# A change to a kernel

A Trainium2 kernel in raw Bass. Each change is traced through the code before it is run; then its result is given, and at the end why.

## The inputs

From the reference program:

~~~python
D_MODEL = 1024
BATCH = 1
SEQ = 512
DEPTH = 2
N_MIXERS = 2
SSM_GROUP = 16
SSM_GROUPS = D_MODEL // SSM_GROUP
SSM_STATE = 64
CONV_WIDTH = 3
FFN_HIDDEN = ((8 * D_MODEL + 3 * 256 - 1) // (3 * 256)) * 256
N_SSM_LAYERS = (DEPTH + 1) // 2
N_CONV_LAYERS = DEPTH // 2
RMS_EPS = 1e-6
DT_MIN = 1e-3
DT_MAX = 1e-1
N_ATTN_LAYERS = (DEPTH + 1) // 2
N_HGRN_LAYERS = DEPTH // 2
ATTN_HEAD_DIM = 64
ATTN_HEADS = D_MODEL // ATTN_HEAD_DIM
DILATED_PATTERNS = ((128, 1), (512, 4), (2048, 16))
N_GROUPS = len(DILATED_PATTERNS)
ROPE_THETA = 10000.0
HGRN_EXPAND = 128
HGRN_HEADS = D_MODEL // HGRN_EXPAND
HGRN_DK = HGRN_EXPAND
HGRN_DV = D_MODEL // HGRN_HEADS
HGRN_CHUNK = 64
D_FF = 4 * D_MODEL
LN_EPS = 1e-5
DEEPNORM_ALPHA = (2 * DEPTH) ** 0.25
DEEPNORM_BETA = (8 * DEPTH) ** -0.25
F32 = jnp.float32
_drawn_inputs = setup_inputs
def setup_inputs(seed=0):
    out = dict(first_inputs(seed))
    for name, value in second_inputs(seed + 1).items():
        if name != "x":
            out[name + "_2"] = value
    return out
def setup_inputs(seed=0):
    import zlib
    import numpy as np
    out = dict(_drawn_inputs(seed))
    spreads = {}
    factors = {'norm1_g': 4.498,
     'norm2_g': 6.319,
     'b_ada': 2.91,
     'ssm_a_re': 64.0,
     'ssm_a_im': 47.384,
     'ssm_log_step': 55.64,
     'ssm_b_re': 64.0,
     'ssm_b_im': 64.0,
     'ssm_c_re': 64.0,
     'ssm_c_im': 64.0,
     'final_g': 2.819,
     'hgrn_norm_g_2': 24.077,
     'lb_logits_2': 8.0}
    for name, (base, spread) in spreads.items():
        noise = np.random.default_rng([zlib.crc32(name.encode()), seed]).standard_normal(out[name].shape)
        drawn = base * np.exp(spread * noise) if base else spread * noise
        out[name] = __import__('jax').numpy.asarray(drawn.astype(out[name].dtype))
    for name, factor in factors.items():
        out[name] = (out[name] * factor).astype(out[name].dtype)
    return out
~~~

## The kernel

This version passes the check below. Parts that the changes do not touch are left out, as marked.

~~~python
import itertools
import math
from contextlib import ExitStack
import numpy as np
from concourse import mybir
from concourse.alu_op_type import AluOpType as ALU
F32 = mybir.dt.float32
F32R = mybir.dt.float32r
BF16 = mybir.dt.bfloat16
I32 = mybir.dt.int32
ACT = mybir.ActivationFunctionType
AX = mybir.AxisListType
P = 128
D = 1024
T = 512
KT = D // P
HALF = 4 * 512
# ... lines 18 to 20 left out
CL = 8
NC_S5 = T // CL
ALPHA = 4 ** 0.25
# ... lines 24 to 30 stand in the diff
P_FFN_A = P_SSM + 4
P_CONV = P_FFN_A + 17
P_CONVO = P_CONV + 8
P_FFN_B = P_CONVO + 2
P_ATTN = P_FFN_B + 17
P_ATTNO = P_ATTN + 24
P_FFN_C = P_ATTNO + 2
P_HGRN = P_FFN_C + 16
P_HGRNO = P_HGRN + 10
P_FFN_D = P_HGRNO + 2
N_PAIRS = P_FFN_D + 16
def hgrn_parts(un):
    p = P_HGRN
# ... lines 44 to 54 left out
def half(h):
    return slice(h * H2, (h + 1) * H2)
def first_halved(n):
    return 6 if n == 1 else 4
def tiles_done(n, k, h):
    f = first_halved(n)
    before = 0 if n == 1 else 10 + 12 * (n - 2)
    return before + (k + 1 if k < f else f + h * (KT - f) + k - f + 1)
# ... lines 63 to 66 left out
    before = 0 if n == 1 else 7 + 9 * (n - 2)
# ... lines 68 to 70 left out
def normed_done(n, k, h):
    return 16 * (n - 1) + 8 * h + k + 1
def norm_bank(n, h):
    return 4 * ((LAST[n] + 1 + h) % 2)
def half_width(p):
    if P_CONV <= p < P_CONVO:
        return (4 * 384, 4 * 384)
    if P_ATTN <= p < P_ATTNO:
        return (4 * 384, 4 * 384)
    if P_HGRN <= p < P_HGRNO:
        return (2048, 2048) if p in (P_HGRN, P_HGRNO - 1) else (1024, 1024)
    if p in (P_FFN_A + 15, P_FFN_A + 16, P_FFN_B + 15, P_FFN_B + 16):
        return (2048, 1024)
    return (2048, 2048)
def build(nc, xT, xU, cT, cC, adap, adaw, bada, norms, s5a, s5bc, s5d, wstream, convw, lnp, hgn, lbl,
          rot, masks, hmask, consts, jsel, gsel, out):
    with ExitStack() as ctx:
        masks = masks.bitcast(BF16)
        def sem(name):
            return ctx.enter_context(nc.semaphore(name))
# ... lines 91 to 114 stand in the diff
        Ft = sb("Ft", [P, 2, 2, 4, 8, 16], c=s5)
        etmp = sb("etmp", [P, 2, 8, 4, 16], c=s5)
        ftmp = sb("ftmp", [P, 2, 4, 8, 16], c=s5)
# ... lines 118 to 123 stand in the diff
        prmi = sb("prmi", [P, 32], I32, c=s5)
        XU = sb("XU", [P, 64, NC_S5], c=s5)
        BC = sb("BC", [P, 4, 32, 16], c=s5)
        RHO = sb("RHO", [P, 32, NC_S5], c=s5)
        CS = sb("CS", [P, 2, 32, NC_S5], c=s5)
        bada_s = sb("bada_s", [P, 48], c=s5)
        cs = sb("cs", [P, KT], c=s5)
        csb = sb("csb", [P, KT, 32], c=s5)
        arow = sb("arow", [P, T], c=s5)
        PH = sb("PH", [P, 7, 32], c=s5)
        SH = sb("SH", [P, 7, 32], c=s5)
        ct = sb("ct", [P, 2 * T], c=s5)
# ... lines 136 to 141 stand in the diff
        AB_f = sb("AB_f", [P, 2, KT], c=s5)
        FT = sb("FT", [P, 2, 4, P], c=s5)
        Kf = sb("Kf", [P, 8, 64], c=s5)
        u_s = sb("u_s", [P, 2, T], c=s5)
        U_s = sb("U_s", [P, 2, 8, NC_S5], c=s5)
        rt = sb("rt", [P, 2, 4 * NC_S5], c=s5)
        Xin = sb("Xin", [P, 2, 4, NC_S5 + 1], c=s5)
        Yi = sb("Yi", [P, 8, 4, 16], c=s5)
# ... lines 150 to 155 stand in the diff
        Wl = sb("Wl", [P, 2, 2 * HALF], F32R, c=ws)
        ws.close()
        WhA, WlA, QKb = [], [], []
        for w, name in ((WhA, "WhA"), (WlA, "WlA")):
# ... lines 160 to 165 stand in the diff
        SQA = nv[:, 1, :]
        at = ExitStack()
# ... lines 168 to 173 left out
        swp = (mu, Rn)
        Pr = (nv[:, 0, :], nv[:, 1, :])
        PT = (nv[:, 2, :], sq[:, 0, :])
        V0T = sq[:, 1, :]
# ... lines 178 to 183 left out
        Hq = (HQ, sq[:, 1, :])
# ... lines 185 to 194 left out
        Hr = (Rn, HS1)
# ... lines 196 to 200 left out
        CVb = sb("CVb", [P, 2 + T], c=cv)
        adab = sb("adab", [P, 2, HALF], c=cv)
        c_act2 = sb("c_act2", [P, D], c=cv)
        bada2 = sb("bada2", [P, 80], c=cv)
        cv.close()
        consts_in = sem("consts_in")
        s5a_in, bc_in, c_in, cst_in = sem("s5a_in"), sem("bc_in"), sem("c_in"), sem("cst_in")
        land_in = [sem("land_in" + str(i)) for i in range(4)]
        ada_pe, rho_done = sem("ada_pe"), sem("rho_done")
        x_in = sem("x_in")
        xu_in = sem("xu_in")
        late_in = sem("late_in")
        raw_in = [sem("raw_in0"), sem("raw_in1")]
        ada2_in = [sem("ada2_in0"), sem("ada2_in1")]
        ada2_used, c2_in, c2_act = sem("ada2_used"), sem("c2_in"), sem("c2_act")
        split_h = sem("split_h")
        split_l = sem("split_l")
        acc_ready = sem("acc_ready")
        free_act = sem("free_act")
        free_dve = sem("free_dve")
        out_done = sem("out_done")
        v_ord = sem("v_ord")
        a_ord = sem("a_ord")
        nm_x = sem("nm_x")
# ... lines 225 to 233 left out
        nm_l = sem("nm_l")
# ... lines 235 to 254 left out
        hid_l = sem("hid_l")
        at_s = {n: sem("at_" + n) for n in (
            "swap",
            "qf",
            "swf",
            "qk",
            "v0t",
# ... lines 262 to 280 left out
        def w_high(p, h, n):
            return w_part(Wh, WhA, p, h, n)
        def w_low(p, h, n):
            return w_part(Wl, WlA, p, h, n)
# ... lines 285 to 327 left out
        HID = {"A": 0, "CV": 22, "B": 30, "C": 52, "D": 84}
        @block.sync
        def _(sp):
            sp.dma_start(S5A[:, :, :], s5a).then_inc(s5a_in, 16)
            sp.dma_start(cs[:, :], cC).then_inc(c_in, 16)
            sp.dma_start(X[:, :, :], xT).then_inc(x_in, 16)
            sp.dma_start(cst[:, 0:3 * P], consts[:, :]).then_inc(cst_in, 16)
            for a in range(2):
                sp.dma_start(raw[:, a, :], adap[a]).then_inc(raw_in[a], 16)
            sp.dma_start(BC[:, :, :, :], s5bc).then_inc(bc_in, 16)
            for i in range(4):
                sp.dma_start(ada_land[i][:, :], adap[2 + i]).then_inc(land_in[i], 16)
            for dst, src in ((BM[:, :, :], hmask[:, 4 * P + T:].rearrange("p (x n) -> p x n", x=2)), (NRM[:, :, :], norms), (bada_s[:, :], bada[:, 0:48]),
                             (S5D[:, :], s5d), (GS[:, :], gsel), (JS[:, :, :], jsel)):
                sp.dma_start(dst, src).then_inc(consts_in, 16)
            for a in range(6, N_ADA_PE):
                sp.wait_ge(ada_pe, a - 5)
                sp.dma_start(raw[:, a % 2, :], adap[a]).then_inc(raw_in[a % 2], 16)
            sp.dma_start(XU[:, :, :], xU).then_inc(xu_in, 16)
            for dst, src in ((LNP[:, :, :], lnp), (CW[:, :, :], convw), (HG[:, :], hgn), (LB[:, 0:2, :], lbl)):
                sp.dma_start(dst, src).then_inc(late_in, 16)
            def load(p, widths):
                for h in range(2):
                    if isinstance(p, int) and p == 0:
                        sp.wait_ge(ada_pe, N_ADA_PE - 1 + h)
                    else:
                        sp.wait_ge(split_l, 2 * p - 1 + h)
                    sp.dma_start(raw[:, h, 0:widths[h]], wstream[p][:, h * HALF:h * HALF + widths[h]]).then_inc(raw_in[h], 16)
            def load_run(first, end):
                with sp.Fori(0, end - first) as i:
                    load(first + i, half_width(first))
            def load_swiglu(first):
                load_run(first, first + 15)
                load(first + 15, half_width(first + 15))
                load(first + 16, half_width(first + 16))
            load(0, half_width(0))
            load_run(1, P_FFN_A)
            load_swiglu(P_FFN_A)
            load_run(P_CONV, P_CONVO)
            load_run(P_CONVO, P_FFN_B)
# ... lines 368 to 389 stand in the diff
            def norm_sums(n, h):
                ln, b, c = LN_INDEX.get(n), norm_bank(n, h), half(h)
                pe.wait_ge(nm_x, tiles_done(n, 7, h))
                pe.wait_ge(nm_sa, square_adds_done(n, 6, h))
                mm(PS[:, b, c], ones_d, SQA[:, c], start=True, stop=False)
                if ln is not None:
                    pe.wait_ge(nm_xs, 2 * ln + h + 1)
                    mm(PS[:, b + 1, c], ones_d, nv[:, 0, c], start=True, stop=False)
                    mm(PS[:, b + 1, c], ones_d, X[:, KT - 1, c], start=False, stop=True).then_inc(nm_mean, 1)
                pe.wait_ge(nm_sq, squares_done(n, 7, h))
                mm(PS[:, b, c], ones_d, sq[:, 1, c], start=False, stop=True).then_inc(nm_mm, 1)
            pe.wait_ge(cst_in, 16)
            for k in range(KT):
                pe.wait_ge(nm_sq, k + 1)
                mm(PS[:, 7, :], ones_d, sq[:, k % 2, :], start=k == 0, stop=k == KT - 1).then_inc(nm_mm, 1)
            pe.wait_ge(s5_s["cact"], 1)
            for k in range(N_ADA_PE):
                if 2 <= k < 6:
                    pe.wait_ge(land_in[k - 2], 16)
                    w = ada_land[k - 2][:, :]
                else:
                    pe.wait_ge(raw_in[k % 2], 16 if k < 2 else 32)
# ... lines 412 to 504 left out
            def wait_pair(p):
                pe.wait_ge(split_l, 2 * p + 2)
# ... lines 507 to 509 left out
            def product(p, s, kt, nt, xh, xl, by_k=False, ready=None, lead=4):
                wait_pair(p)
                w = nt * P
                def one(k, m):
# ... lines 514 to 520 left out
                    if k == kt - 1:
                        last.then_inc(acc_ready, 1 if m < nt - 1 else 5 - nt)
# ... lines 523 to 590 left out
            def last_product(p, n, kt):
                wait_pair(p)
                s = p % 2
                for h in range(2):
                    c = half(h)
                    for i, m in enumerate((0, 2, 1, 3) if n == 1 else range(4)):
# ... lines 597 to 602 left out
                        if i % 2:
                            last.then_inc(acc_ready if h else acc_half, 2 if h else 1)
# ... lines 605 to 648 left out
            def attn_tile(un, i):
                p, m = P_ATTN + 3 * un + i // 3, i % 3
                if m == 0:
                    pe.wait_ge(split_l, 2 * p + 2)
# ... lines 653 to 655 left out
                last.then_inc(acc_ready, 2 if m == 2 and i < 6 else 1)
            def attn_values(un, i):
# ... lines 658 to 667 left out
                last.then_inc(acc_ready, 2 if i == 7 else 1)
# ... lines 669 to 683 left out
            def scores(un, r):
                if r == 0:
                    pe.wait_ge(at_s["qk"], 6 * (un + 1))
                    if un == 0:
                        pe.wait_ge(late_in, 16 * 6)
                        pe.wait_ge(free_act, P_ATTN)
                        pe.wait_ge(free_dve, P_ATTN)
# ... lines 691 to 727 left out
            for un in range(8):
                if un == 0:
# ... lines 730 to 736 stand in the diff
                                last = attn_k_half(m, k, h)
                                if h == 1 and k == KT - 1:
                                    last.then_inc(acc_ready, 2 if m == 2 else 1)
# ... lines 740 to 752 left out
            p = P_ATTNO
            filler = iter([(m, k) for m in range(4) for k in range(KT - 1)])
            def out_part(m, k):
                c0 = (k // 4) * HALF + (k % 4) * 512 + m * P
# ... lines 757 to 775 left out
            for m in range(4):
                out_part(m, KT - 1).then_inc(acc_ready, 1)
            last_product(P_ATTNO + 1, 5, KT)
            sq_relu(P_FFN_C, 5, "C")
            def hg_tile(part, m, bank, ks, inc=0):
# ... lines 781 to 788 left out
                if inc:
                    last.then_inc(acc_ready, inc)
            def hg_values(part, r, bank, inc=0):
# ... lines 792 to 800 left out
                if inc:
                    last.then_inc(acc_ready, inc)
# ... lines 803 to 839 left out
            def hg_mean(un, h):
                pe.wait_ge(hg_s["sq"], 2 * un + h + 1)
                mm(PS[:, HO[un][h] + 1, :], ones_h, sq[:, h, :], start=True, stop=True).then_inc(hg_s["ms"], 1)
            def hg_core(un, fill):
# ... lines 844 to 851 left out
                hg_out(un, 1)
                hg_mean(un, 0)
# ... lines 854 to 860 stand in the diff
                hg_values(hgrn_parts(0)[2], r, 6, 4 if r == 3 else 0)
            def unit_fill(un):
                fp, qp, vp = hgrn_parts(un)
                def fill(i):
                    if i == 0:
                        pe.wait_ge(split_l, 2 * vp[0] + 2)
# ... lines 867 to 869 left out
                    elif i == 4:
                        pe.wait_ge(split_l, 2 * fp[0] + 2)
                        pe.wait_ge(hg_s["st"], 2 * un)
                        hg_tile(fp, 0, 0, range(4))
                    else:
                        hg_tile(fp, 0, 0, range(4, KT), 1)
                        hg_tile(fp, 1, 1, range(KT), 3)
                        pe.wait_ge(split_l, 2 * qp[0] + 2)
# ... lines 878 to 882 left out
            def last_fill(i):
                fp, qp, vp = hgrn_parts(3)
                if i == 0:
                    pe.wait_ge(split_l, 2 * fp[0] + 2)
# ... lines 887 to 889 left out
                elif i == 4:
                    pe.wait_ge(split_l, 2 * qp[0] + 2)
# ... lines 892 to 905 left out
            def out_fill(i):
                if i == 0:
                    pe.wait_ge(split_l, 2 * P_HGRNO + 2)
# ... lines 909 to 918 left out
            for k in (6, 7):
                pe.wait_ge(hg_s["gl"], k + 1)
                for m in range(4):
                    last = hg_out_part(m, k)
                    if k == 7:
                        last.then_inc(acc_ready, 1)
# ... lines 925 to 928 left out
        def _(act):
            o = Order(act, a_ord)
            A = nc.scalar.activation
            def squares(n, ks, h=None):
                c = slice(0, T) if h is None else half(h)
                for k in ks:
                    if n:
                        act.wait_ge(nm_x, tiles_done(n, k, h))
# ... lines 937 to 942 left out
                    A(SQA if n and k == 0 else sq[:, k % 2, c], X[:, k, c], ACT.Square).then_inc(nm_sq, 1)
            def rsqrt_estimate(n, h):
                c = half(h)
                act.wait_ge(nm_v, 1 + halves_done(n, h))
                o.link(A(nv[:, 1, c], nv[:, 2, c], ACT.Ln))
                A(Rn[:, c], nv[:, 1, c], ACT.Exp, scale=-0.5).then_inc(nm_r0, 1)
            def split(p, widths):
                s = p % 2
                for h in range(2):
                    act.wait_ge(raw_in[h], 16 * (2 + p + 1))
# ... lines 953 to 958 stand in the diff
            def normed(n, h, ks, shift):
                c = half(h)
                for k in ks:
                    act.wait_ge(nm_t, normed_done(n, k, h))
                    if shift is None:
                        nc.scalar.copy(class_half(Hh[:, k, :], h), X[:, k, c].rearrange("p (n r) -> p n r", r=4)).then_inc(nm_h, 1)
                        continue
                    t = tmp[:, k % 4, c]
                    if n < 8:
                        A(Hh[:, k, c], t, ACT.Identity, bias=shift(k)).then_inc(nm_h, 1)
                    if n in LN_INDEX:
                        A(X[:, k, c], t, ACT.Identity, bias=shift(k)).then_inc(nm_xb if n < 8 else nm_l, 1)
            def norm(n, shift=None):
# ... lines 972 to 976 left out
                rsqrt_estimate(n, 0)
                normed(n, 0, (0, 1), shift)
# ... lines 979 to 986 stand in the diff
            act.wait_ge(c_in, 16)
            A(csb[:, :, :], cs[:, :].rearrange("p (k o) -> p k o", o=1).broadcast_to([P, KT, 32]), ACT.Silu).then_inc(s5_s["cact"], 1)
# ... lines 989 to 1003 left out
            nc.scalar.copy(RHO[:, :, 1:], prm[:, 12, :].rearrange("p (i o) -> p i o", o=1).broadcast_to([P, 32, NC_S5 - 1])).then_inc(rho_done, 1)
            act.wait_ge(s5_s["rn"], 1)
            nc.scalar.copy(PS[:, 2, :], Rn[:, :]).then_inc(s5_s["rnp"], 1)
            act.wait_ge(ada_pe, N_ADA_PE)
            nc.scalar.copy(arow[:, :], PS[:, 3, :]).then_inc(s5_s["row"], 1)
            def s5_ft(t):
                if t:
                    act.wait_ge(s5_s["inc"], t)
                for c in range(2):
                    act.wait_ge(s5_s["tr"], 2 * t + c + 1)
                    nc.scalar.copy(FT[:, c, :, :].rearrange("p i s -> p (i s)"), PS[:, 1, :]).then_inc(s5_s["ftc"], 1)
                if t >= 2:
                    act.wait_ge(s5_s["kx"], t - 1)
                nc.scalar.copy(Bb[:, t % 2].rearrange("p c (i h) -> p c i h", i=4), Ft[:, t % 2, :, :, 0, :]).then_inc(s5_s["bb"], 1)
# ... lines 1018 to 1029 left out
            for t in range(KT):
# ... lines 1031 to 1043 left out
                nc.scalar.copy(Gh[:, t, :], PS[:, 7, :]).then_inc(s5_s["gh"], 1)
# ... lines 1045 to 1047 left out
            for j in range(4):
# ... lines 1049 to 1055 left out
                for m in range(2):
                    if j:
                        act.wait_ge(hid_f, 2 * (j - 1) + m + 1)
                    if j < 3:
                        act.wait_ge(acc_ready, 4 * p + 3 + m)
                        A(tmp[:, m, :], PS[:, 4 * (p % 2) + 2 + m, :], ACT.Sigmoid).then_inc(hid_t, 1)
                    else:
                        act.wait_ge(acc_half, m + 1)
                        A(tmp[:, m, half(0)], half_tile(p, 0, 2 * m + 1), ACT.Sigmoid).then_inc(hid_t, 1)
# ... lines 1065 to 1067 left out
            def gate_half1(m):
                p = P_SSM + 3
                act.wait_ge(acc_ready, 4 * p + 2 * m + 2)
                A(tmp[:, m, half(1)], half_tile(p, 1, 2 * m + 1), ACT.Sigmoid).then_inc(hid_t, 1)
# ... lines 1072 to 1093 left out
            def up_pair(p, func, g0, nt):
                ahead(p)
                for m in range(nt):
                    t = hc[1] + m
                    act.wait_ge(acc_ready, 4 * p + m + 1)
                    if t >= 4:
                        act.wait_ge(hid_l, t - 3)
# ... lines 1101 to 1103 left out
                for m in range(nt):
                    t = hc[1] + m
                    act.wait_ge(hid_f, 10 + t + 1)
                    nc.scalar.copy(Gh[:, g0 + m, :], tmp[:, t % 4, :]).then_inc(hid_h, 1)
# ... lines 1108 to 1124 left out
            A(LB[:, 2, :], LB[:, 2, :], ACT.Sigmoid).then_inc(lb_done, 1)
            for j in range(8):
# ... lines 1127 to 1129 left out
                act.wait_ge(acc_ready, 4 * p + 2)
                act.wait_ge(hid_l, t)
# ... lines 1132 to 1135 left out
                nc.scalar.copy(Gh[:, j, :], tmp[:, 3, :]).then_inc(hid_h, 1)
# ... lines 1137 to 1142 left out
            def attn_swap(un, i):
                n = 6 * un + i
                act.wait_ge(acc_ready, 4 * (P_ATTN + 3 * un + i // 3) + i % 3 + 1)
# ... lines 1146 to 1155 left out
            def attn_pt(un, r):
                for h in range(2):
# ... lines 1158 to 1160 left out
                    nc.scalar.copy(PT[h][:, :], PS[:, 4 + h, :]).then_inc(at_s["ptc"], 1)
            def attn_v0t(un):
                act.wait_ge(acc_ready, 4 * (P_ATTN + 3 * un + 2) + 1)
                if un:
                    act.wait_ge(at_s["v0x"], 2 * un)
                for f in range(2):
                    nc.scalar.copy(by_block(V0T, f), by_class2(PS[:, attn_bank(un, 6), :], f)).then_inc(at_s["v0t"], 1)
            def attn_v12(un, i):
                act.wait_ge(acc_ready, 4 * (P_ATTN + 3 * un + 2) + i - 4)
                if un:
                    act.wait_ge(at_s["o"], 4 * un)
                nc.scalar.copy(V12[:, 2 * i - 14:2 * i - 12, :].rearrange("p r e -> p (r e)"), PS[:, attn_bank(un, i), :]).then_inc(at_s["v"], 1)
            def attn_v0(un):
# ... lines 1174 to 1187 stand in the diff
                    if i == 0:
                        if un:
                            attn_v12(un - 1, 8)
# ... lines 1191 to 1197 left out
                        attn_v12(un, 7)
                    if un and i % 2 == 0 and i < 8:
# ... lines 1200 to 1206 stand in the diff
            act.wait_ge(at_s["v0"], 16)
            act.sem_inc(free_act, 2)
            attn_exp(7, 0)
            attn_pt(7, 0)
            ahead(P_ATTNO)
# ... lines 1212 to 1217 left out
            down_pair(P_ATTNO + 1)
            norm(5, lambda k: LNP[:, 1, k:k + 1])
# ... lines 1220 to 1227 left out
            sq_relu(P_FFN_C)
            norm(6, lambda k: LNP[:, 3, k:k + 1])
            def hg_gates(un):
                fp, qp, vp = (x[0] for x in hgrn_parts(un))
                if un:
                    act.wait_ge(hg_s["gl"], 2 * un)
                for h in range(2):
# ... lines 1235 to 1240 stand in the diff
                    A(Hf[h][:, :], Hf[h][:, :], ACT.Ln).then_inc(hg_s["ln"], 1)
                for h in range(2):
                    g = 2 * un + h
                    act.wait_ge(hg_s["b"], g + 1)
                    A(Heb[h][:, :], Hb[h][:, :], ACT.Exp).then_inc(hg_s["ex"], 1)
                    act.wait_ge(hg_s["k1"], g + 1)
# ... lines 1247 to 1258 stand in the diff
            def hg_copy_values(un):
                pv = hgrn_parts(un)[2][0]
                bank = 4 if un else 6
                act.wait_ge(acc_ready, 4 * (pv + 1))
                if un:
                    act.wait_ge(hg_s["o"], 2 * un)
                nc.scalar.copy(HV[:, :, :], PS[:, bank:bank + 2, :].rearrange("p b (r e) -> p (b r) e", r=2)).then_inc(hg_s["v"], 1)
            def hg_core(un, p2, p3):
                for h in range(2):
# ... lines 1268 to 1270 left out
                    nc.scalar.copy(HkT[h][:, :], PS[:, HB[un][h] + 1, :]).then_inc(hg_s["ktc"], 1)
                split_next(p2)
                for h in range(2):
                    g = 2 * un + h
                    act.wait_ge(hg_s["o"], g + 1)
                    A(sq[:, h, :], PS[:, HO[un][h], :], ACT.Square).then_inc(hg_s["sq"], 1)
                    nc.scalar.copy(Hkd[h][:, :], PS[:, HO[un][h], :]).then_inc(hg_s["oc"], 1)
# ... lines 1278 to 1282 left out
                for h in range(2):
# ... lines 1284 to 1288 left out
                    nc.scalar.copy(Gh[:, g, :], Hon[:, :]).then_inc(hg_s["gh"], 1)
# ... lines 1290 to 1297 left out
            act.sem_inc(free_act, P_HGRNO - P_HGRN)
            hg_core(3, P_HGRNO + 1, None)
            act.sem_inc(free_act, 1)
            down_pair(P_HGRNO + 1)
            norm(7, lambda k: LNP[:, 5, k:k + 1])
            sq_relu(P_FFN_D)
            norm(8, lambda k: LNP[:, 7, k:k + 1])
        @block.vector
        def _(dve):
# ... lines 1307 to 1310 left out
            def low(p, widths):
                s = p % 2
                for h in range(2):
# ... lines 1314 to 1319 stand in the diff
            def newton(r, v, a, b):
                link(TT(a, r, r, ALU.mult))
# ... lines 1322 to 1427 left out
            STT(Rn[:, :], yv[:, :], 1.5, PS[:, 5, :], ALU.add, ALU.mult).then_inc(s5_s["rn"], 1)
            dve.wait_ge(s5_s["rn"], 1)
            def s5_u(t):
                if t >= 2:
                    dve.wait_ge(s5_s["fir"], t - 1)
                STT(u_s[:, t % 2, :], X[:, t, :], AB_f[:, 0, t:t + 1], PS[:, 2, :], ALU.mult, ALU.mult).then_inc(s5_s["xr"], 1)
# ... lines 1434 to 1438 left out
            def s5_kf(t):
# ... lines 1440 to 1443 left out
                STT(Kf[:, 0, :], BM[:, 1, :], S5D[:, t:t + 1], Kf[:, 0, :], ALU.mult, ALU.add).then_inc(s5_s["kf"], 1)
# ... lines 1445 to 1482 left out
            def s5_low(t):
                dve.wait_ge(s5_s["gh"], t + 1)
                TT(Gl[:, t, :], PS[:, 7, :], Gh[:, t, :].bitcast(F32), ALU.subtract).then_inc(s5_s["gl"], 1)
# ... lines 1486 to 1527 left out
            def ada2(a):
                dve.wait_ge(ada2_in[a % 2], 16 * (a // 2 + 1))
                for m in range(2):
                    w = adab[:, a % 2, m * D:(m + 1) * D]
                    x = 2 * ADA2[a] + m
                    ins = STT(w, w, 1.0, c_act2[:, :], ALU.mult, ALU.mult, accum_out=MODS[:, x:x + 1])
                    if m:
                        ins.then_inc(ada2_used, 1)
                    else:
                        step(ins)
            def add_square(n, k, h=0):
                f = first_halved(n)
                c = slice(0, T) if k < f else half(h)
                dve.wait_ge(nm_sq, squares_done(n, k, h))
                if k > 1:
                    dve.wait_ge(nm_sa, square_adds_done(n, k - 1, h))
                TT(SQA[:, c], SQA[:, c], sq[:, k % 2, c], ALU.add).then_inc(nm_sa, 1)
            for j in range(4):
                p = P_SSM + j
                ahead(p)
# ... lines 1548 to 1556 stand in the diff
                    link(STT(AM[:, 1, :], MODS[:, 32:40], 1.0, NRM[:, 1, :], ALU.add, ALU.mult))
                    dve.sem_inc(s5_s["mods"], 1)
                if j == 1:
                    add_square(1, 1)
                elif j:
                    add_square(1, 2 * j - 2)
                    add_square(1, 2 * j - 1)
                if j == 3:
                    break
                for m in range(2):
# ... lines 1567 to 1569 left out
                    STT(tmp[:, 2 + m, :], v, MODS[:, 16 + t:17 + t], tmp[:, m, :], ALU.mult, ALU.mult).then_inc(hid_f, 1)
                    dve.wait_ge(hid_f, t + 1)
                    TT(X[:, t, :], X[:, t, :], tmp[:, 2 + m, :], ALU.add).then_inc(nm_x, 1)
                dve.sem_inc(free_dve, 1)
            def gated_tile(m, h):
                p, t, c = P_SSM + 3, 6 + m, half(h)
                dve.wait_ge(hid_t, 6 + 2 * h + m + 1)
                STT(tmp[:, 2 + m, c], half_tile(p, h, 2 * m), MODS[:, 16 + t:17 + t], tmp[:, m, c], ALU.mult, ALU.mult).then_inc(hid_f, 1)
                dve.wait_ge(hid_f, 6 + 2 * h + m + 1)
                TT(X[:, t, c], X[:, t, c], tmp[:, 2 + m, c], ALU.add).then_inc(nm_x, 1)
# ... lines 1580 to 1605 left out
            def scaled(n, k, h):
# ... lines 1607 to 1609 left out
                if n in LN_INDEX:
                    if k >= AHEAD:
                        if n == 8 and k >= 4:
                            dve.wait_ge(nm_l, normed_done(8, k - 4, h))
                        link(TT(t, X[:, k, c], mu[:, c], ALU.subtract))
                    STT(t, t, gain(k), Rn[:, c], ALU.mult, ALU.mult).then_inc(nm_t, 1)
                elif bias is None:
                    STT(X[:, k, c], X[:, k, c], gain(k), Rn[:, c], ALU.mult, ALU.mult).then_inc(nm_t, 1)
                else:
                    STT(t, X[:, k, c], gain(k), Rn[:, c], ALU.mult, ALU.mult).then_inc(nm_t, 1)
            def lowp(n, k, h):
# ... lines 1621 to 1625 left out
                dve.wait_ge(nm_h, normed_done(n, k, h))
                if bias is None:
                    TT(class_half(Hl[:, k, :], h), X[:, k, c].rearrange("p (n r) -> p n r", r=4), class_half(hh, h), ALU.subtract).then_inc(nm_l, 1)
                else:
                    STT(Hl[:, k, c], tmp[:, k % 4, c], bias(k), hh[:, c], ALU.add, ALU.subtract).then_inc(nm_l, 1)
            def normed(n, h, ks):
                for k in ks:
                    if k == 0:
                        scaled(n, 0, h)
                    if k + 1 < KT:
                        scaled(n, k + 1, h)
                    lowp(n, k, h)
            for m in range(2):
                gated_tile(m, 0)
            add_square(1, 6, 0)
            rstd(1, 0)
            normed(1, 0, (0, 1))
            gated_tile(0, 1)
            normed(1, 0, (2, 3))
            gated_tile(1, 1)
            add_square(1, 6, 1)
            dve.wait_ge(nm_x, tiles_done(1, 7, 1))
            dve.sem_inc(free_dve, 1)
            normed(1, 0, range(4, KT))
            rstd(1, 1)
            normed(1, 1, range(KT))
            def last_down(p, n, add):
# ... lines 1653 to 1660 stand in the diff
                        dve.wait_ge(acc_half, 2 * (n - 1) + k // 2 - 1)
                    add(k, PS[:, 4 * (p % 2) + 2 * h + k // 2 - 2, :].rearrange("p (m n) -> p m n", m=2), c)
                    if ln is not None:
                        for x in (k, k + 1) if k == 4 else (k,):
                            dve.wait_ge(nm_x, tiles_done(n, x, h))
                            sync()
                            ins = TT(nv[:, 0, c], nv[:, 0, c], X[:, x, c], ALU.add)
                            if x < KT - 2:
# ... lines 1669 to 1674 stand in the diff
                tiles(4, 0)
                tiles(6, 0)
                rstd(n, 0)
                normed(n, 0, (0, 1))
                tiles(4, 1)
                normed(n, 0, (2, 3))
                tiles(6, 1)
# ... lines 1682 to 1689 stand in the diff
                TT(Gl[:, g, :], tmp[:, t % 4, :], Gh[:, g, :].bitcast(F32), ALU.subtract).then_inc(hid_l, 1)
            def up_swiglu(p, g0):
                ahead(p)
                for m in range(2):
                    t = hc[1] + m
                    dve.wait_ge(hid_t, hc[0] + m + 1)
                    dve.wait_ge(acc_ready, 4 * p + 3 + m)
# ... lines 1697 to 1703 left out
            def down(p, m0, add, final=None, ln=False, fetch=True):
                if fetch:
                    ahead(p)
                for m in range(4):
                    dve.wait_ge(acc_ready, 4 * p + m + 1)
# ... lines 1709 to 1712 left out
                    ins.then_inc(nm_x, 1)
                    k = m0 + m
                    if ln and k:
                        dve.wait_ge(nm_x, tiles_done(final, k, 0))
# ... lines 1717 to 1720 left out
                else:
                    dve.wait_ge(nm_x, tiles_done(final, m0 + 3, 0))
# ... lines 1723 to 1725 left out
            def swiglu(p0, g2, n):
                p = p0
                for tiles in DFF_CHUNKS0:
                    for j in range(tiles // 2):
# ... lines 1730 to 1733 left out
                        if p == P_FFN_A + 1:
                            dve.wait_ge(ada2_used, 16)
                            link(TT(MODS[:, 40:48], MODS[:, 40:48], bada2[:, 24:32], ALU.add))
                        p += 1
                    for d in range(2):
                        if tiles == DFF_CHUNKS0[2] and d == 1:
                            if n == 2:
                                dve.wait_ge(ada2_used, len(ADA2))
# ... lines 1742 to 1752 left out
            def gated2(g2):
                def add(k, ps, c):
                    for m in range(2):
                        STT(X[:, k + m, c], ps[:, m, :], MODS[:, g2 + k + m:g2 + k + m + 1], X[:, k + m, c], ALU.mult, ALU.add).then_inc(nm_x, 1)
# ... lines 1757 to 1765 left out
            def deepnorm2(first, n_xb=0):
                def add(k, ps, c):
# ... lines 1768 to 1770 left out
                    if first:
                        STT(x, x, ALPHA, ps, ALU.mult, ALU.add).then_inc(nm_x, 2)
                    else:
                        TT(x, x, ps, ALU.add).then_inc(nm_x, 2)
# ... lines 1775 to 1795 left out
            dve.wait_ge(late_in, 16 * 4)
            TT(LB[:, 2, :], LB[:, 1, :], LB[:, 0, :], ALU.subtract).then_inc(lb_diff, 1)
            link(V_.memset(CVb[:, 0:2], 0.0))
            for j in range(8):
# ... lines 1800 to 1804 left out
                dve.wait_ge(acc_ready, 4 * p + 4)
# ... lines 1806 to 1813 left out
                TT(Gl[:, j, :], tmp[:, 3, :], Gh[:, j, :].bitcast(F32), ALU.subtract).then_inc(hid_l, 1)
# ... lines 1815 to 1819 left out
            dve.wait_ge(late_in, 16 * 6)
# ... lines 1821 to 1850 left out
            def attn_out(un):
                dve.wait_ge(at_s["o"], 4 * un + 4)
                src = PS[:, 6, :].rearrange("p (r n) -> p r n", r=4)
# ... lines 1854 to 1863 stand in the diff
                    if un and i % 2 == 0 and i < 8:
                        attn_max(un - 1, i // 2)
                    if 1 <= i < 7:
                        attn_rot(un, i - 1)
                    if un and i % 2 == 0 and i < 8:
# ... lines 1869 to 1875 stand in the diff
                attn_max(7, r)
                attn_weights(7, r)
                if r == 0:
                    ahead(P_ATTNO)
# ... lines 1880 to 1882 left out
            down(P_ATTNO, 0, deepnorm(True), 5, True, False)
            last_down(P_ATTNO + 1, 5, deepnorm2(True))
            sq_relu(P_FFN_C, 6)
            dve.wait_ge(late_in, 16 * 8)
            dve.wait_ge(lb_done, 1)
            def hg_gates(un):
                for h in range(2):
                    g = 2 * un + h
                    lb, oml = LB[:, 2, g:g + 1], LB[:, 3, g:g + 1]
                    dve.wait_ge(hg_s["sf"], 4 * un + 2 * h + 1)
# ... lines 1893 to 1898 stand in the diff
                    V_.tensor_tensor_scan(Hb[h][:, :], RST[:, :], Hf[h][:, :], 0.0, ALU.mult, ALU.add).then_inc(hg_s["b"], 1)
                    dve.wait_ge(hg_s["b"], g + 1)
                    bb = Hb[h][:, :].rearrange("p (c i) -> p c i", i=64)
                    TT(Hf[h][:, :].rearrange("p (c i) -> p c i", i=64), bb[:, :, 63:64].broadcast_to([P, 8, 64]), bb, ALU.subtract).then_inc(hg_s["bd"], 1)
                for h in range(2):
                    g = 2 * un + h
                    dve.wait_ge(hg_s["k1"], g + 1)
                    dve.wait_ge(hg_s["ex"], 3 * g + 3)
# ... lines 1907 to 1920 stand in the diff
            def hg_states(un, h):
                g = 2 * un + h
# ... lines 1923 to 1938 left out
            def hg_normed(un, h):
# ... lines 1940 to 1944 left out
                STT(Hon[:, :], Hkd[h][:, :], HG[:, g:g + 1], Hr[h][:, :], ALU.mult, ALU.mult).then_inc(hg_s["on"], 1)
            def hg_low(un, h):
                g = 2 * un + h
                dve.wait_ge(hg_s["gh"], g + 1)
                TT(Gl[:, g, :], Hon[:, :], Gh[:, g, :].bitcast(F32), ALU.subtract).then_inc(hg_s["gl"], 1)
# ... lines 1950 to 1973 left out
            dve.sem_inc(free_dve, P_HGRNO - P_HGRN)
# ... lines 1975 to 1979 left out
        def _(pool):
# ... lines 1981 to 1988 left out
            def s5_f(t):
# ... lines 1990 to 1997 left out
                TTg(Ft[:, b, 0], ftmp[:, 0], ftmp[:, 1], ALU.subtract).then_inc(s5_s["f"], 1)
# ... lines 1999 to 2026 left out
            for a in range(len(ADA2)):
                if a >= 2:
                    pool.wait_ge(ada2_used, a - 1)
                pool.dma_start(adab[:, a % 2, :], adaw[ADA2[a] - N_ADA_PE]).then_inc(ada2_in[a % 2], 16)
# ... lines 2031 to 2089 left out
    for un in range(8):
# ... lines 2091 to 2105 left out
    for un in range(1, 3):
# ... lines 2107 to 2170 left out
~~~

## The check

Each version is built for the chip and then run in the instruction-level simulator with its race detector on. The run must end, and the outputs must be finite and agree with the reference within bounds. A version can fail by a data race, a semaphore race, a deadlock, NaN or inf, wrong values, a read of memory that it has not written, or a refusal by the build. The simulator fills memory that was never written with NaN and refuses most reads of bytes that still belong to an earlier tile.

## Change 1, to the kernel above

~~~diff
--- before.py
+++ after.py
@@ -24,7 +24,8 @@
 RMS_EPS, LN_EPS = 1e-6, 1e-5
 N_ADA = 24
 N_ADA_PE = 8
-ADA2 = [a for j in range(4) for a in (8 + j, 12 + 2 * j, 13 + 2 * j)] + list(range(20, 2 * N_ADA))
+ADA2 = [8, 12, 13, 9, 14, 15, 10, 11, 16, 17, 18, 19] + list(range(20, 2 * N_ADA))
+ADA2_END = (3, 7, 10, 12)
 NEG = -1.0e30
 KEY0 = (0, 0, 32, 64)
 P_SSM = 0
@@ -91,24 +92,21 @@
         def sb(name, shape, dt=F32, c=ctx):
             return c.enter_context(nc.sbuf_tensor(name, shape, dt))
         X = sb("X", [P, KT, T])
+        cst = sb("cst", [P, 3 * P + 4])
+        ident, ones_d, ones_h = cst[:, 0:P], cst[:, P:2 * P], cst[:, 2 * P:3 * P]
+        NRM = sb("NRM", [P, 5, KT])
+        sq = sb("sq", [P, 2, T])
+        Rn = sb("Rn", [P, T])
         land = ExitStack()
-        ada_land = [sb("ada_land" + str(i), [P, HALF], c=land) for i in range(4)]
+        ada_land = [sb("ada_land" + str(i), [P, HALF], c=land) for i in range(2)]
+        sb("gap_land", [P, 4, KT], c=land)
+        ada_land += [sb("ada_land" + str(i), [P, HALF], c=land) for i in range(2, 4)]
         land.close()
         Gh = sb("Gh", [P, KT, T], F32R)
+        LB = sb("LB", [P, 4, KT])
         Gl = sb("Gl", [P, KT, T], F32R)
         raw = sb("raw", [P, 2, HALF])
-        cst = sb("cst", [P, 3 * P + 4])
-        ident, ones_d, ones_h = cst[:, 0:P], cst[:, P:2 * P], cst[:, 2 * P:3 * P]
-        MODS = sb("MODS", [P, 96])
-        NRM = sb("NRM", [P, 5, KT])
-        AM = sb("AM", [P, 4, KT])
-        LNP = sb("LNP", [P, 8, KT])
-        CW = sb("CW", [P, 3, KT])
-        HG = sb("HG", [P, KT])
-        LB = sb("LB", [P, 4, KT])
         S5D = sb("S5D", [P, KT])
-        sq = sb("sq", [P, 2, T])
-        Rn = sb("Rn", [P, T])
         PS = ctx.enter_context(nc.psum_tensor("PS", [P, 8, 512], F32))
         s5 = ExitStack()
         Et = sb("Et", [P, 2, 2, 8, 4, 16], c=s5)
@@ -118,6 +116,7 @@
         nC = sb("nC", [P, 2, 32, 16], c=s5)
         Bb = sb("Bb", [P, 2, 2, 64], c=s5)
         pad = sb("pad", [P, 384], c=s5)
+        sb("gap5", [P, 8], c=s5)
         AB_U = sb("AB_U", [P, 8, 16], c=s5)
         S5A = sb("S5A", [P, 3, 32], c=s5)
         BM = sb("BM", [P, 2, 64], c=s5)
@@ -136,6 +135,7 @@
         GS = sb("GS", [P, P + 8], c=s5)
         ABg = sb("ABg", [P, 8, 16], c=s5)
         JS = sb("JS", [1, 8, P], c=s5)
+        sb("gap5b", [P, 736], c=s5)
         prm = sb("prm", [P, 24, 32], c=s5)
         AP_ = sb("AP_", [P, 2, 9, 32], c=s5)
         QP = sb("QP", [P, 2, 8, 32], c=s5)
@@ -150,6 +150,7 @@
         yv = sb("yv", [P, T], c=s5)
         s5.close()
         Hh = sb("Hh", [P, KT, T], F32R)
+        sb("gap", [P, 8])
         Hl = sb("Hl", [P, KT, T], F32R)
         ws = ExitStack()
         Wh = sb("Wh", [P, 2, 2 * HALF], F32R, c=ws)
@@ -160,6 +161,11 @@
             for s in range(2):
                 w.append(sb(name + str(s), [P, 8 * 384], F32R))
                 QKb.append(sb(name + "_QK" + str(s), [P, 2, T]))
+        HG = sb("HG", [P, KT])
+        MODS = sb("MODS", [P, 96])
+        LNP = sb("LNP", [P, 8, KT])
+        AM = sb("AM", [P, 4, KT])
+        CW = sb("CW", [P, 3, KT])
         tmp = sb("tmp", [P, 4, T])
         nv = sb("nv", [P, 3, T])
         mu = sb("mu", [P, T])
@@ -368,22 +374,24 @@
             load_swiglu(P_FFN_B)
             load(P_ATTN, half_width(P_ATTN))
             load(P_ATTN + 1, half_width(P_ATTN + 1))
-            sp.wait_ge(nm_x, tiles_done(4, 7, 1))
+            sp.wait_ge(hid_l, HID["C"])
             for dst, src in ((ROT[:, :, :], rot[:, :, :]), (MK[:, :, :], masks[:, :, :])):
                 sp.dma_start(dst, src).then_inc(late_in, 16)
             load_run(P_ATTN + 2, P_ATTNO)
-            load_run(P_ATTNO, P_HGRN)
-            load(P_HGRN, half_width(P_HGRN))
-            load(P_HGRN + 1, half_width(P_HGRN + 1))
-            sp.wait_ge(nm_x, tiles_done(6, 7, 1))
+            load_run(P_ATTNO, P_FFN_C + 2)
+            sp.wait_ge(nm_x, tiles_done(5, 7, 1))
             for dst, src in ((HM[:, :, :], hmask[:, 0:4 * P].rearrange("p (r k) -> p r k", r=4)), (RST[:, :], hmask[:, 4 * P:4 * P + T])):
                 sp.dma_start(dst, src).then_inc(late_in, 16)
-            load_run(P_HGRN + 2, P_HGRNO - 1)
+            load_run(P_FFN_C + 2, P_HGRN)
+            load(P_HGRN, half_width(P_HGRN))
+            load_run(P_HGRN + 1, P_HGRNO - 1)
             load_run(P_HGRNO - 1, N_PAIRS)
-            for h in range(2):
-                sp.wait_ge(nm_l, normed_done(8, 7, h))
-                sp.dma_start(out[:, :, half(h)], X[:, :, half(h)]).then_inc(out_done, 16)
-            sp.wait_ge(out_done, 32)
+            sp.wait_ge(nm_l, normed_done(8, 7, 0))
+            sp.dma_start(out[:, :, half(0)], X[:, :, half(0)]).then_inc(out_done, 16)
+            for k in range(0, KT, 2):
+                sp.wait_ge(nm_l, normed_done(8, k + 1, 1))
+                sp.dma_start(out[:, k:k + 2, half(1)], X[:, k:k + 2, half(1)]).then_inc(out_done, 16)
+            sp.wait_ge(out_done, 16 * 5)
         @block.tensor
         def _(pe):
             mm = nc.tensor.matmul
@@ -730,7 +738,7 @@
                     wait_pair(P_ATTN)
                     for h in range(2):
                         for k in range(KT):
-                            if h == 0 and k == 3:
+                            if h == 0 and k == 4:
                                 norm_sums(4, 1)
                             pe.wait_ge(nm_l, normed_done(4, k, h))
                             for m in range(3):
@@ -854,7 +862,6 @@
                 fill(4)
                 hg_mean(un, 1)
                 fill(5)
-            pe.wait_ge(late_in, 16 * 8)
             first_product(P_HGRN, 4, 6, 6)
             wait_pair(P_HGRN + 1)
             for r in range(4):
@@ -953,6 +960,14 @@
                     if h == 0 and p >= 2:
                         act.wait_ge(acc_ready, 4 * (p - 1))
                     nc.scalar.copy(w_high(p, h, widths[h]), raw[:, h, 0:widths[h]]).then_inc(split_h, 1)
+            def split_half(p, h):
+                act.wait_ge(raw_in[h], 16 * (2 + p + 1))
+                if h == 0:
+                    act.wait_ge(acc_ready, 4 * (p - 1))
+                if p == P_ATTNO:
+                    act.wait_ge(at_s["s"], 28)
+                w = half_width(p)[h]
+                nc.scalar.copy(w_high(p, h, w), raw[:, h, 0:w]).then_inc(split_h, 1)
             def ahead(p):
                 if p + 1 < N_PAIRS:
                     split(p + 1, half_width(p + 1))
@@ -979,8 +994,13 @@
                 squares(n, (4, 5), 1)
                 normed(n, 0, (2, 3), shift)
                 squares(n, (6, 7), 1)
-                normed(n, 0, range(4, KT), shift)
+                normed(n, 0, (4, 5), shift)
+                if n == 4:
+                    split_half(P_ATTN + 1, 0)
+                normed(n, 0, (6, 7), shift)
                 rsqrt_estimate(n, 1)
+                if n == 4:
+                    split_half(P_ATTN + 1, 1)
                 normed(n, 1, range(KT), shift)
                 if n in LN_INDEX and n < 8:
                     act.wait_ge(nm_xb, 16 * (LN_INDEX[n] + 1))
@@ -1174,14 +1194,6 @@
                 for i, lo, hi in ((9, 0, 4), (10, 4, 6)):
                     act.wait_ge(at_s["v0x"], 2 * un + i - 8)
                     nc.scalar.copy(V0[:, lo:hi, :].rearrange("p j e -> p (j e)"), PS[:, attn_bank(un, i), 0:(hi - lo) * P]).then_inc(at_s["v0"], 1)
-            def split_half(p, h):
-                act.wait_ge(raw_in[h], 16 * (2 + p + 1))
-                if h == 0:
-                    act.wait_ge(acc_ready, 4 * (p - 1))
-                if p == P_ATTNO:
-                    act.wait_ge(at_s["s"], 28)
-                w = half_width(p)[h]
-                nc.scalar.copy(w_high(p, h, w), raw[:, h, 0:w]).then_inc(split_h, 1)
             for un in range(8):
                 p = P_ATTN + 3 * un
                 for i in range(9):
@@ -1200,7 +1212,7 @@
                         attn_exp(un - 1, i // 2)
                     if un and i % 2 == 1:
                         attn_pt(un - 1, i // 2)
-                    if i % 3 < 2:
+                    if i % 3 < 2 and (un or i > 1):
                         split_half(p + i // 3 + 1, i % 3)
             attn_v12(7, 8)
             attn_v0(7)
@@ -1235,6 +1247,8 @@
                     act.wait_ge(acc_ready, 4 * fp + 1 + h)
                     A(Hf[h][:, :], PS[:, h, :], ACT.Sigmoid).then_inc(hg_s["sf"], 1)
                     A(Hemb[h][:, :], PS[:, h, :], ACT.Sigmoid, scale=-1.0).then_inc(hg_s["sf"], 1)
+                if 0 < un < 3:
+                    split_next(P_HGRN + 3 * un + 2)
                 nc.scalar.preload_act_table_set("natural_log_exp_and_others")
                 for h in range(2):
                     act.wait_ge(hg_s["f"], 2 * un + h + 1)
@@ -1247,12 +1261,12 @@
                     A(Hemb[h][:, :], Hb[h][:, :], ACT.Exp, scale=-1.0).then_inc(hg_s["ex"], 1)
                     act.wait_ge(hg_s["bd"], g + 1)
                     A(Hf[h][:, :], Hf[h][:, :], ACT.Exp).then_inc(hg_s["ex"], 1)
-                if un < 3:
-                    split_next(P_HGRN + 3 * un + 2)
                 act.wait_ge(hg_s["ex"], 6 * un + 6)
                 for h in range(2):
                     act.wait_ge(acc_ready, 4 * qp + HG_Q_ACC[un] + 1 + h)
                     A(Hb[h][:, :], PS[:, 2 + h, :], ACT.Sigmoid).then_inc(hg_s["sg"], 1)
+                if un == 0:
+                    split_next(P_HGRN + 2)
             def split_next(p):
                 for h in range(2):
                     split_half(p, h)
@@ -1314,6 +1328,10 @@
                     dve.wait_ge(split_h, 2 * p + h + 1)
                     w = w_high(p, h, widths[h]).bitcast(F32)
                     TT(w_low(p, h, widths[h]), raw[:, h, 0:widths[h]], w, ALU.subtract).then_inc(split_l, 1)
+            def low_half(p, h):
+                dve.wait_ge(split_h, 2 * p + h + 1)
+                w = half_width(p)[h]
+                TT(w_low(p, h, w), raw[:, h, 0:w], w_high(p, h, w).bitcast(F32), ALU.subtract).then_inc(split_l, 1)
             def ahead(p):
                 if p + 1 < N_PAIRS:
                     low(p + 1, half_width(p + 1))
@@ -1548,9 +1566,9 @@
                 if j == 0:
                     dve.wait_ge(late_in, 16 * 4)
                     dve.wait_ge(c2_act, 1)
-                for i in range(3):
-                    ada2(3 * j + i)
-                dve.wait_ge(ada2_used, 3 * j + 3)
+                for a in range(ADA2_END[j - 1] if j else 0, ADA2_END[j]):
+                    ada2(a)
+                dve.wait_ge(ada2_used, ADA2_END[j])
                 link(TT(MODS[:, 16 + 2 * j:18 + 2 * j], MODS[:, 16 + 2 * j:18 + 2 * j], bada2[:, 2 * j:2 * j + 2], ALU.add))
                 if j == 3:
                     link(TT(MODS[:, 24:40], MODS[:, 24:40], bada2[:, 8:24], ALU.add))
@@ -1653,8 +1671,12 @@
                 ln = LN_INDEX.get(n)
                 def tiles(k, h):
                     c = half(h)
-                    for x in (k - 2, k - 1) if k == 6 else range(1, 4) if h == 0 else ():
-                        add_square(n, x, h)
+                    if k == 6 and h == 1:
+                        add_square(n, 4, 1)
+                        add_square(n, 5, 1)
+                    if k == 4 and h == 0:
+                        for x in range(1, 4):
+                            add_square(n, x)
                     if h:
                         dve.wait_ge(acc_ready, 4 * p + k - 2)
                     else:
@@ -1669,6 +1691,9 @@
                                 step(ins)
                             else:
                                 ins.then_inc(nm_xs, 1)
+                    if k == 4 and h == 0:
+                        add_square(n, 4, 0)
+                        add_square(n, 5, 0)
                     if k == 6:
                         add_square(n, 6, h)
                 ahead(p)
@@ -1682,8 +1707,13 @@
                 dve.wait_ge(nm_x, tiles_done(n, 7, 1))
                 dve.sem_inc(free_dve, 1)
                 normed(n, 0, range(4, KT))
+                if n == 4:
+                    low_half(P_ATTN + 1, 0)
                 rstd(n, 1)
-                normed(n, 1, range(KT))
+                normed(n, 1, range(4))
+                if n == 4:
+                    low_half(P_ATTN + 1, 1)
+                normed(n, 1, range(4, KT))
             hc = [10, 0]
             def hidden_out(t, g):
                 dve.wait_ge(hid_h, t + 1)
@@ -1854,10 +1884,6 @@
                 hi = Gh[:, un, :].rearrange("p (n r) -> p r n", r=4)
                 link(V_.tensor_copy(hi, src))
                 TT(Gl[:, un, :].rearrange("p (n r) -> p r n", r=4), src, hi.bitcast(F32), ALU.subtract).then_inc(at_s["otl"], 1)
-            def low_half(p, h):
-                dve.wait_ge(split_h, 2 * p + h + 1)
-                w = half_width(p)[h]
-                TT(w_low(p, h, w), raw[:, h, 0:w], w_high(p, h, w).bitcast(F32), ALU.subtract).then_inc(split_l, 1)
             for un in range(8):
                 p = P_ATTN + 3 * un
                 for i in range(9):
@@ -1869,7 +1895,7 @@
                         attn_weights(un - 1, i // 2)
                     if un and i == 8:
                         attn_out(un - 1)
-                    if i % 3 < 2:
+                    if i % 3 < 2 and (un or i > 1):
                         low_half(p + i // 3 + 1, i % 3)
                 dve.sem_inc(free_dve, 3 if un < 7 else 2)
             for r in range(4):
@@ -1893,6 +1919,8 @@
                     TS(Hf[h][:, :], Hf[h][:, :], oml, lb, ALU.mult, ALU.add).then_inc(hg_s["f"], 1)
                     dve.wait_ge(hg_s["sf"], 4 * un + 2 * h + 2)
                     TS(Hkd[h][:, :], Hemb[h][:, :], oml, None, ALU.mult).then_inc(hg_s["k1"], 1)
+                if 0 < un < 3:
+                    low_next(P_HGRN + 3 * un + 2)
                 for h in range(2):
                     g = 2 * un + h
                     dve.wait_ge(hg_s["ln"], g + 1)
@@ -1907,14 +1935,14 @@
                     TT(Hke[h][:, :], Hkd[h][:, :], Hf[h][:, :], ALU.mult).then_inc(hg_s["ke"], 1)
                     dve.wait_ge(hg_s["ke"], g + 1)
                     TT(Hkd[h][:, :], Hkd[h][:, :], Hemb[h][:, :], ALU.mult).then_inc(hg_s["kd"], 1)
-                if un < 3:
-                    low_next(P_HGRN + 3 * un + 2)
                 for h in range(2):
                     g = 2 * un + h
                     dve.wait_ge(hg_s["sg"], g + 1)
                     link(TT(Hq[h][:, :], PS[:, 2 + h, :], Hb[h][:, :], ALU.mult))
                     TT(Hq[h][:, :], Hq[h][:, :], Heb[h][:, :], ALU.mult).then_inc(hg_s["qd"], 1)
                 dve.wait_ge(hg_s["kd"], 2 * un + 2)
+                if un == 0:
+                    low_next(P_HGRN + 2)
             def low_next(p):
                 for h in range(2):
                     low_half(p, h)
~~~

### Trace

1. The hunks in order.
 - `ADA2` is reordered and `ADA2_END` added.
 - cst, NRM, sq and Rn move before Gh. `gap_land` (32 floats) splits ada_land, and LB sits between Gh and Gl.
 - `gap5` (8), `gap5b` (736) and `gap` (8) are added. HG, MODS, LNP, AM and CW move behind the weights.
 - On SP, ROT/MK wait for hid_l 52, HM/RST for norm 5's tiles, the load runs are regrouped, and the output goes as 5 DMAs.
 - On PE, norm_sums(4,1) moves from k=3 to k=4, and a late_in wait goes.
 - On ACT and DVE, the split of pair P_ATTN+1 moves into norm 4, the HGRN splits move inside hg_gates, and add_square(4/5, 0) moves into tiles(4,0).

2. Pair numbers: P_SSM 0, FFN_A 4, CONV 21, CONVO 29, FFN_B 31, ATTN 48, ATTNO 72, FFN_C 74, HGRN 90, HGRNO 100.

3. ADA2. `x = 2 * ADA2[a] + m`. At j=0, a=0..2 gives blocks 8, 12, 13, and `MODS[:, 16:18]` needs block 8. At j=1, a=3..6 gives 9, 14, 15, 10, and columns 18:20 need 9. At j=2, a=7..9 gives 11, 16, 17, and columns 20:22 need 10, done at j=1. At j=3, a=10, 11 gives 18, 19, and columns 22:24 need 11, done at j=2. Columns 24:40 need 12..19, all done. The waits are 3, 7, 10, 12 against one `ada2_used` per a. Later, `ada2_used, 16` covers indices 12..15, blocks 20..23, for `MODS[:, 40:48]`. Parity and `16 * (a // 2 + 1)` follow the index a, and the pool loads by the same index. This agrees.

4. Early-written small tiles. SP loads LNP, CW, HG and LB without a wait while the S5 tiles are live. Does one share bytes with them? Floats from the common base: Et, Ft end 4096; etmp, ftmp, nC 7168; Bb 7424; pad 7808; gap5 7816; AB_U 7944; S5A 8040; BM 8168; prmi 8200; XU 12296; BC 14344; RHO 16392; CS 20488; bada_s, cs, csb 20800; arow 21312; PH, SH 21760; ct 22784; GS, ABg 23048; JS 24072; gap5b 24808.
 The later set: Hh ends 4096, gap 4104, Hl 8200, Wh and Wl 24584 (WhA/WlA/QKb likewise 4 × 4096), HG 24592, MODS 24688, LNP 24752, AM 24784, CW 24808. All five lie in 24584..24808, inside gap5b (24072..24808).

5. LB. Gh is 4096 floats, LB 32, Gl 4096; the land stack is 4096, `gap_land` 32, 4096. LB lies on the gap exactly. The ada_land tiles cover Gh and Gl as before.

6. tmp, nv and mu now start at 24808, 26856 and 28392, over prm through part of u_s. tmp is first written by the printed gates `A(tmp[:, m, :], ...)`, after `acc_ready` of the SSM products, which consume every Gh/Gl tile of S5. SQA (27368..27880) is first written by norm 1's squares, later still. The wait before the pool's adab DMAs is left out; the overlap with the tail of S5 is of the same kind, and c_act2, behind adab, lies beyond yv's end 32320 if the cv stack starts at or after mu's end.

7. Space. The sizes at the S5 peak add up to 18388 + 32320 = 50708 floats, 202832 bytes, against about 212992 usable. The tail tiles grow by 8 floats, and their total cannot be formed.

8. ROT/MK. hid_l reaches 22 + 8 + 22 = 52 after FFN_B's hidden tiles. Can SP block what produces it? Pairs up to 49 load before the wait, and pair 49 needs only split_l 97 and 98, from the lows of pair 48 in `ahead(47)`. adab's last use is in swiglu n=2 and CVb belongs to the conv, so both precede FFN_B. ROT's exact overlay is left out. The printed `late_in, 16 * 4` waits on DVE precede count 52 in queue order, so the new increments cannot meet them.

9. HM/RST. SP loads 72..75, then waits for tiles_done(5,7,1). Norm 5 needs pair 73 and `ahead` reaches 74, so there is no cycle. DVE's and PE's `late_in, 16 * 6` waits precede norm 5's tiles. Widths: 72..89 are (2048, 2048), 90 is the same, 91..98 are 1024, 99 is 2048. Each run is uniform.

10. Removed PE wait for late_in 128. Does PE read HM unguarded? HM's readers are left out. DVE waits 128 before hg_gates, and PE's core work waits on its products (qd, kd by name), so an order through DVE exists for such reads. first_product(P_HGRN) reads weights and Hh/Hl.

11. Pair 49 in norm 4. `split_half(49, 0)` waits acc_ready 192 = 4·48, already needed by tile 7's DVE wait 4·47+4. Slot 1 held pair 47, which PE has finished. ACT then does its normed calls; DVE does normed(0, 4..7), low_half(0), rstd, normed(1, 0..3), low_half(1). low_half(1) waits split_h 100, issued by ACT before its normed(4,1). Neither waits on the other's later work. For un=0 the old calls i=0, 1 are excluded on both engines, so split_h and split_l counts stay exact. Pair 50's load waits split_l 99, after the raw half is read.

12. PE's norm_sums(4,1) before k=4 needs tiles(6,1); DVE finishes that before normed(0, 4). PE at k=3 needs only normed(0, (2,3)). No cycle.

13. add_square. The new order is 1, 2, 3, 4h0, 5h0, 6h0, 4h1, 5h1, 6h1, the sequence square_adds_done counts. For (4,0) and (5,0) ACT needs nm_x for tiles 4 and 5, both written by `add(4, ...)` just before, and the slots freed by adds 2 and 3. It closes.

14. HGRN splits. At un=1 pair 95 needs acc_ready 376; the f tiles of pair 93 give increments 1 then 3, so ACT's own wait for 374 already means 376. Pair 95's raw half needs split_l of pair 94, which precedes 95's low in DVE order. DVE reaches `low_next(95)` after sf only, which ACT issues before its split. At un=0 `split_next(92)` needs 364, product 90, and DVE's low follows its sg wait, which ACT satisfies first. PE needs pair 92 only from fill(0) on. The definitions of split_next and low_next precede any call.

15. Output. The first wait is normed_done(8,7,0); the half-1 waits are 16·7+8+k+2 for k = 0, 2, 4, 6. ACT increments nm_l after each X write in tile order. Five DMAs give 80, the final wait.

16. Every count and address formed from printed lines agrees. The riskiest new access is the unguarded early load of LNP, CW and HG among S5 tiles, closed by `sb("gap5b", [P, 736], c=s5)`, which ends at 24808 exactly where CW ends. What stays open is the overlay of ROT/MK and HM/RST. The forecast is a pass.

Verdict before the run: it passes the check (chance of passing: 84 in 100).

### Result

The version passed the check. It also gave the right result on a Trainium2 chip.

## Why change 1 passed

A near version failed with a data race:

~~~text
RaceCondition: Single-core race (core 0)
WRITE(LB) without proper synchronization with prior op WRITE(ada_land2) that updates land_in2 to 16, but this WRITE only waited on land_in2 >= 0. Both are SDMA packets (numbered per (queue, engine) ring, over the whole run, in the order their producers registered them): prior is packets on HWDGE queue of SP (qSPDynamicHW) engines 0,1,2,3,4,5,6,7,8,9,10,11,12,13,14,15 (#9 on engine 0); current is packets on HWDGE queue of SP (qSPDynamicHW) engines 0,1,2,3,4,5,6,7,8,9,10,11,12,13,14,15 (#23 on engine 0): same ring (engine 0), but no packet from #9 up to (not including) #23 carries DMB or WB, and [cut]
[cut]
~~~

From that version to this one:

~~~diff
--- before.py
+++ after.py
@@ -99,5 +99,7 @@
         Rn = sb("Rn", [P, T])
         land = ExitStack()
-        ada_land = [sb("ada_land" + str(i), [P, HALF], c=land) for i in range(4)]
+        ada_land = [sb("ada_land" + str(i), [P, HALF], c=land) for i in range(2)]
+        sb("gap_land", [P, 4, KT], c=land)
+        ada_land += [sb("ada_land" + str(i), [P, HALF], c=land) for i in range(2, 4)]
         land.close()
         Gh = sb("Gh", [P, KT, T], F32R)
@@ -105,5 +107,5 @@
         Gl = sb("Gl", [P, KT, T], F32R)
         raw = sb("raw", [P, 2, HALF])
-        HG = sb("HG", [P, KT])
+        S5D = sb("S5D", [P, KT])
         PS = ctx.enter_context(nc.psum_tensor("PS", [P, 8, 512], F32))
         s5 = ExitStack()
@@ -115,4 +117,5 @@
         Bb = sb("Bb", [P, 2, 2, 64], c=s5)
         pad = sb("pad", [P, 384], c=s5)
+        sb("gap5", [P, 8], c=s5)
         AB_U = sb("AB_U", [P, 8, 16], c=s5)
         S5A = sb("S5A", [P, 3, 32], c=s5)
@@ -133,4 +136,5 @@
         ABg = sb("ABg", [P, 8, 16], c=s5)
         JS = sb("JS", [1, 8, P], c=s5)
+        sb("gap5b", [P, 736], c=s5)
         prm = sb("prm", [P, 24, 32], c=s5)
         AP_ = sb("AP_", [P, 2, 9, 32], c=s5)
@@ -147,5 +151,5 @@
         s5.close()
         Hh = sb("Hh", [P, KT, T], F32R)
-        S5D = sb("S5D", [P, KT])
+        sb("gap", [P, 8])
         Hl = sb("Hl", [P, KT, T], F32R)
         ws = ExitStack()
@@ -158,4 +162,9 @@
                 w.append(sb(name + str(s), [P, 8 * 384], F32R))
                 QKb.append(sb(name + "_QK" + str(s), [P, 2, T]))
+        HG = sb("HG", [P, KT])
+        MODS = sb("MODS", [P, 96])
+        LNP = sb("LNP", [P, 8, KT])
+        AM = sb("AM", [P, 4, KT])
+        CW = sb("CW", [P, 3, KT])
         tmp = sb("tmp", [P, 4, T])
         nv = sb("nv", [P, 3, T])
@@ -201,8 +210,4 @@
         bada2 = sb("bada2", [P, 80], c=cv)
         cv.close()
-        MODS = sb("MODS", [P, 96])
-        LNP = sb("LNP", [P, 8, KT])
-        AM = sb("AM", [P, 4, KT])
-        CW = sb("CW", [P, 3, KT])
         consts_in = sem("consts_in")
         s5a_in, bc_in, c_in, cst_in = sem("s5a_in"), sem("bc_in"), sem("c_in"), sem("cst_in")
~~~

The easiest place to break is `LB`. SP loads `LB[:, 0:2, :]` after only `ada_pe` waits of 1 and 2, which cover PE steps k=0 and 1. PE takes `land_in[0]` at k=2 and `land_in[2]` at k=4, so nothing on SP orders the load after the `ada_land2` DMA or its reading.

In floats from the start of Gh, Gh ends at 4096 and LB takes 4096..4128. In the near version four contiguous 2048-float tiles put ada_land2 at 4096..6144, over LB. The message names exactly that pair, WRITE(LB) after WRITE(ada_land2), with land_in2 waited only to 0. Both are on SP's queue; the Trainium skill says that a later DMA through the same engine is not ordered after an earlier one's write and that the completion semaphore is what orders them.

Here `sb("gap_land", [P, 4, KT], c=land)` takes 4096..4128, so ada_land2 starts at 4128, where Gl starts. In the kernel before the change LB had bytes of its own, after `raw`.

The other moved tiles hold likewise: HG through CW fill 24584..24808, inside gap5b's 24072..24808. The near version had `HG` after `raw` and MODS, LNP, AM and CW behind `cv.close()`, so its message shows nothing about those placements.

The trace in hindsight. The forecast was right. Step 5 decided it: "LB lies on the gap exactly" recounts correctly (Gh 4096 floats, two land tiles 4096, gap and LB 32 each), though it does not spell out that SP's LB load lacks a land_in wait. Step 16 ranked gap5b as the riskiest place; the only race shown was at gap_land, which step 5 had closed. The phrase "without a wait" in step 4 is loose: the `ada_pe` waits of 1 and 2 stand before those loads on SP. Steps 6, 8, 10, 13 and 14 rest partly on left-out lines: the pool's wait before adab, the ROT and HM overlays, the readers of HM, the body of `square_adds_done`, and `hgrn_parts`. The pass settles for the simulator the ROT/MK and HM/RST overlay doubt and the removed PE `late_in` wait; the right result on the chip agrees for the run made.

To carry over. When a change moves a tile that is loaded early by DMA, add up the offsets of every closed stack over the same bytes and check that the tile falls on a gap, because sharing a queue does not order a later DMA after an earlier DMA's write.
